# Separate buffers for the final residual-and-norm stage of the expert layer, with a smaller second gather-line pool

A Trainium2 kernel in Tile, reviewed for correctness before it was run.

## The reference

~~~python
import jax
import jax.numpy as jnp
from jax import lax
import numpy as np
D_MODEL = 1024
BATCH = 1
SEQ = 1024
DEPTH = 1
EPS = 1e-6
HG_HEADS = 8
HG_DK = 128
HG_DV = D_MODEL // HG_HEADS
HG_KW = HG_HEADS * HG_DK
HG_VW = HG_HEADS * HG_DV
HG_CHUNK = 32
CONV_WIDTH = D_MODEL
CONV_K = 31
IN_SIZES = (HG_KW, HG_KW, HG_VW, HG_VW, CONV_WIDTH, CONV_WIDTH, D_MODEL, D_MODEL)
IN_SPLITS = tuple(int(s) for s in np.cumsum(IN_SIZES)[:-1])
N_IN = sum(IN_SIZES)
PEER_HEADS = 8
PEER_NKEYS = 128
PEER_EXPERTS = PEER_NKEYS * PEER_NKEYS
PEER_DQ = 256
PEER_TOPK = 16
PEER_BLOCK = 128
kernel_name = 'hybrid_hgrn2_conformer_peer_adaln'
def rms_norm(x, g):
    xf = x.astype(jnp.float32)
    y = xf * lax.rsqrt(jnp.mean(xf * xf, axis=-1, keepdims=True) + EPS)
    return (y * g.astype(jnp.float32)).astype(x.dtype)
def layer_norm(x, g, b):
    xf = x.astype(jnp.float32)
    mu = jnp.mean(xf, axis=-1, keepdims=True)
    xc = xf - mu
    y = xc * lax.rsqrt(jnp.mean(xc * xc, axis=-1, keepdims=True) + EPS)
    return (y * g.astype(jnp.float32) + b.astype(jnp.float32)).astype(x.dtype)
def hgrn2_chunkwise(q, k, v, logf):
    B, S, H, dk = q.shape
    dv = v.shape[-1]
    n = S // HG_CHUNK
    def to_chunks(t):
        return t.reshape(B, n, HG_CHUNK, H, t.shape[-1]).transpose(1, 0, 3, 2, 4)
    causal = jnp.tril(jnp.ones((HG_CHUNK, HG_CHUNK), dtype=bool))
    def step(state, inp):
        qt, kt, vt, lt = inp
        bcum = jnp.cumsum(lt, axis=2)
        rel = bcum[:, :, :, None, :] - bcum[:, :, None, :, :]
        decay = jnp.exp(jnp.where(causal[:, :, None], rel, -jnp.inf))
        scores = jnp.einsum('bhtk,bhsk,bhtsk->bhts', qt, kt, decay)
        o = jnp.einsum('bhts,bhsv->bhtv', scores, vt)
        o = o + jnp.einsum('bhtk,bhkv->bhtv', qt * jnp.exp(bcum), state)
        blast = bcum[:, :, -1:, :]
        state = (jnp.exp(blast[:, :, 0, :])[..., None] * state
                 + jnp.einsum('bhsk,bhsv->bhkv', kt * jnp.exp(blast - bcum), vt))
        return state, o
    s0 = jnp.zeros((B, H, dk, dv), jnp.float32)
    _, o = lax.scan(step, s0, (to_chunks(q), to_chunks(k), to_chunks(v), to_chunks(logf)))
    return o.transpose(1, 0, 3, 2, 4).reshape(B, S, H, dv)
def causal_depthwise_conv(u, w, b):
    y = lax.conv_general_dilated(
        u, w[:, None, :].astype(u.dtype), window_strides=(1,),
        padding=((CONV_K - 1, 0),), dimension_numbers=('NWC', 'WIO', 'NWC'),
        feature_group_count=u.shape[-1])
    return y + b
def peer_layer(h, w_q, sub_keys, u_tab, v_tab):
    B, S, D = h.shape
    T = B * S
    hf = h.reshape(T, D)
    q = (hf @ w_q).reshape(T, PEER_HEADS, 2, PEER_DQ // 2)
    s = jnp.einsum('thpd,hpnd->thpn', q, sub_keys)
    sc, idx = lax.top_k(s, PEER_TOPK)
    cand = (sc[:, :, 0, :, None] + sc[:, :, 1, None, :]).reshape(T, PEER_HEADS, PEER_TOPK * PEER_TOPK)
    cidx = (idx[:, :, 0, :, None] * PEER_NKEYS + idx[:, :, 1, None, :]).reshape(T, PEER_HEADS, PEER_TOPK * PEER_TOPK)
    top_sc, pos = lax.top_k(cand, PEER_TOPK)
    eidx = jnp.take_along_axis(cidx, pos, axis=-1)
    gate = jax.nn.softmax(top_sc.astype(jnp.float32), axis=-1).astype(h.dtype)
    nb = T // PEER_BLOCK
    def block(args):
        hb, eb, gb = args
        act = jax.nn.gelu(jnp.einsum('thkd,td->thk', u_tab[eb], hb), approximate=False)
        return jnp.einsum('thk,thkd->td', gb * act, v_tab[eb])
    y = lax.map(block, (hf.reshape(nb, PEER_BLOCK, D),
                        eidx.reshape(nb, PEER_BLOCK, PEER_HEADS, PEER_TOPK),
                        gate.reshape(nb, PEER_BLOCK, PEER_HEADS, PEER_TOPK)))
    return y.reshape(B, S, D)
def setup_inputs(seed: int = 0) -> dict:
    key = jax.random.key(seed)
    ks = jax.random.split(key, 24)
    L = DEPTH
    def nrm(k, shape, scale):
        return jax.random.normal(k, shape, jnp.float32) * scale
    return {
        'x': nrm(ks[0], (BATCH, SEQ, D_MODEL), 1.0),
        'c': nrm(ks[1], (BATCH, D_MODEL), 1.0),
        'ada_w': nrm(ks[2], (L, D_MODEL, 6 * D_MODEL), 0.5 * D_MODEL ** -0.5),
        'ada_b': nrm(ks[3], (L, 6 * D_MODEL), 0.02),
        'norm1_g': 1.0 + nrm(ks[4], (L, D_MODEL), 0.02),
        'w_in': nrm(ks[5], (L, D_MODEL, N_IN), D_MODEL ** -0.5),
        'lb_logits': nrm(ks[6], (L + 1, HG_KW), 0.5),
        'hg_norm_g': 1.0 + nrm(ks[7], (L, HG_VW), 0.02),
        'w_a': nrm(ks[8], (L, HG_VW, D_MODEL), HG_VW ** -0.5),
        'conv_w': nrm(ks[9], (L, CONV_K, CONV_WIDTH), CONV_K ** -0.5),
        'conv_b': nrm(ks[10], (L, CONV_WIDTH), 0.02),
        'conv_ln_g': 1.0 + nrm(ks[11], (L, CONV_WIDTH), 0.02),
        'conv_ln_b': nrm(ks[12], (L, CONV_WIDTH), 0.02),
        'w_b': nrm(ks[13], (L, CONV_WIDTH, D_MODEL), CONV_WIDTH ** -0.5),
        'w_out': nrm(ks[14], (L, D_MODEL, D_MODEL), D_MODEL ** -0.5),
        'norm2_g': 1.0 + nrm(ks[15], (L, D_MODEL), 0.02),
        'peer_wq': nrm(ks[16], (L, D_MODEL, PEER_HEADS * PEER_DQ), D_MODEL ** -0.5),
        'peer_keys': nrm(ks[17], (L, PEER_HEADS, 2, PEER_NKEYS, PEER_DQ // 2), (PEER_DQ // 2) ** -0.5),
        'peer_u': nrm(ks[18], (L, PEER_EXPERTS, D_MODEL), D_MODEL ** -0.5),
        'peer_v': nrm(ks[19], (L, PEER_EXPERTS, D_MODEL), PEER_HEADS ** -0.5),
        'final_g': 1.0 + nrm(ks[20], (D_MODEL,), 0.02),
    }
def reference(x, c, ada_w, ada_b, norm1_g, w_in, lb_logits, hg_norm_g, w_a, conv_w, conv_b,
              conv_ln_g, conv_ln_b, w_b, w_out, norm2_g, peer_wq, peer_keys, peer_u, peer_v,
              final_g):
    B, S, D = x.shape
    lower_bounds = jnp.cumsum(jax.nn.softmax(lb_logits.astype(jnp.float32), axis=0), axis=0)
    def heads(t):
        return t.reshape(B, S, HG_HEADS, -1)
    h = x
    for l in range(DEPTH):
        ada = (jax.nn.silu(c) @ ada_w[l] + ada_b[l])[:, None, :]
        sh1, sc1, g1, sh2, sc2, g2 = jnp.split(ada, 6, axis=-1)
        u = rms_norm(h, norm1_g[l]) * (1 + sc1) + sh1
        z = u @ w_in[l]
        zq, zf, zi, zg, zca, zcb, zga, zgb = jnp.split(z, IN_SPLITS, axis=-1)
        lb = lower_bounds[l]
        f = lb + (1.0 - lb) * jax.nn.sigmoid(zf.astype(jnp.float32))
        o = hgrn2_chunkwise(heads(zq.astype(jnp.float32)), heads(1.0 - f),
                            heads(zi.astype(jnp.float32)), heads(jnp.log(f)))
        o = rms_norm(o, hg_norm_g[l].reshape(HG_HEADS, HG_DV)).reshape(B, S, HG_VW).astype(x.dtype)
        y_a = (o * jax.nn.silu(zg)) @ w_a[l]
        glu = zca * jax.nn.sigmoid(zcb)
        cv = causal_depthwise_conv(glu, conv_w[l], conv_b[l])
        cv = jax.nn.silu(layer_norm(cv, conv_ln_g[l], conv_ln_b[l]))
        y_b = cv @ w_b[l]
        merged = jax.nn.sigmoid(zga) * y_a + jax.nn.sigmoid(zgb) * y_b
        h = h + g1 * (merged @ w_out[l])
        u2 = rms_norm(h, norm2_g[l]) * (1 + sc2) + sh2
        h = h + g2 * peer_layer(u2, peer_wq[l], peer_keys[l], peer_u[l], peer_v[l])
    return rms_norm(h, final_g)
_drawn_inputs = setup_inputs
def setup_inputs(seed=0):
    import zlib
    import numpy as np
    out = dict(_drawn_inputs(seed))
    spreads = {}
    factors = {'ada_b': 3.433,
     'norm1_g': 8.0,
     'hg_norm_g': 22.152,
     'conv_b': 64.0,
     'conv_ln_g': 64.0,
     'conv_ln_b': 64.0,
     'norm2_g': 52.561,
     'final_g': 8.098}
    for name, (base, spread) in spreads.items():
        noise = np.random.default_rng([zlib.crc32(name.encode()), seed]).standard_normal(out[name].shape)
        drawn = base * np.exp(spread * noise) if base else spread * noise
        out[name] = jnp.asarray(drawn.astype(out[name].dtype))
    for name, factor in factors.items():
        out[name] = (out[name] * factor).astype(out[name].dtype)
    return out
~~~

## The kernel before

This version deadlocked:

~~~text
DeadlockException: Deadlock detected!
Tile gt_27843 (needed by I-27844, InstDMACopy from kernel.py::931) is waiting for a slot of tag 'gt' (without tag= or offset=, a tile's tag is its name) of pool 'gat0' (bufs=2); all of that tag's slots are held by gt_27790, gt_27808.
Tile gt_28127 (needed by I-28130, InstDMACopy from kernel.py::718) is waiting for a slot of tag 'gt' (without tag= or offset=, a tile's tag is its name) of pool 'gat1' (bufs=4); all of that tag's slots are held by gt_27799, gt_27845, gt_28006, gt_28076.
If the tiles on a line above must be live at the same time, raise bufs= for their tag or give some of them another tag.
  line 1067, in kernel: with _tile.TileContext(nc, schedule_with_timeline_sim=True) as tc:
~~~

Parts that the change does not touch are left out, as marked.

~~~python
from collections import deque
from contextlib import ExitStack
import numpy as np
import concourse.bass as bass
from concourse import mybir
F32 = mybir.dt.float32
F32R = mybir.dt.float32r
BF16 = mybir.dt.bfloat16
I32 = mybir.dt.int32
U32 = mybir.dt.uint32
AF = mybir.ActivationFunctionType
OP = mybir.AluOpType
AX = mybir.AxisListType
PSUM = bass.MemoryType.PSUM
P = 128
S = 1024
D = 1024
KB = D // P
EPS = 1e-6
TAPS = 31
HALO = TAPS - 1
HEADS = 8
TOPK = 16
NKEYS = 128
T = 512
NB = T // P
CHUNKS = S // T
PASSES = [([0, 1, 2], 3), ([4, 5, 6], 2)]
WIDE = 3
DENSE = [b for bs, nu in PASSES for b in bs[:nu]]
MIXED = [b for bs, nu in PASSES for b in bs[nu:]]
GATHERED = [3, 7]
IGRP = 8
TG = 16
LAG = 2
AHEAD = 2
RATE_PICK = 0.6
RATE_GATHER = 0.2
HASTE = 1.05
LATER = 300
SOONER = 300
REC_BUFS = 2
NORM_RATE = 0.5
NORM_AT = 1
END_WAIT = 12
ACC = 2
REC_RATE = 1.4
GL_BUFS = 4
BEATS = 2
GAT_BUFS = 2
GAT_MORE = 4
VRAW = 3
TAP_RATE = 0.9
ADA_RATE = 0.15
ROWS = [TOPK // (a + 1) for a in range(TOPK)]
NCAND = sum(ROWS)
LEVELS = [64, 32, 16, 8, 4, 2]
NEG = -3.0e38
LBMIN = 2.0 ** -63
SEL = 4
def bcast_row(ap, n):
    return bass.AP(tensor=ap.tensor, offset=ap.offset, ap=[[0, P], [1, n]])
class Side:
    def __init__(self):
        self.jobs = []
    def start(self, gen, rate):
        self.jobs.append([gen, rate, 0.0, 0])
        return self.jobs[-1]
    def tick(self, tc=None, later=0):
        if tc:
            tc.cur_priority += later
        for job in list(self.jobs):
            job[2] += job[1]
            while job[2] >= 1:
                job[2] -= 1
                job[3] += 1
                if next(job[0], self) is self:
                    self.jobs.remove(job)
                    break
        if tc:
            tc.cur_priority -= later
    def drain(self, n=None):
        while self.jobs and n != 0:
            for _ in self.jobs.pop(0)[0]:
                pass
            n = n and n - 1
    def until(self, ready):
        while not ready():
            for job in list(self.jobs):
                next(job[0], None)
def layer_kernel(tc, a, out):
    def tile_pool(name, bufs, **kw):
        return tc.tile_pool(name=name, bufs=bufs, reuse_waits="tile", **kw)
    nc = tc.nc
    side, rec, norm, tail = Side(), Side(), Side(), Side()
    taps, due = deque(), [0.0]
    def work_taps(n):
        while n and taps:
            f, *args = taps.popleft()
            f(*args)
            n -= 1
    beats, seen = deque(maxlen=BEATS), [0]
    def tick():
        code = nc.cur_bb.bb.instructions
        n = len(code)
        for i in range(n - 1, seen[0] - 1, -1):
            if code[i].engine == mybir.EngineType.DVE:
                beats.append(code[i].name)
                break
        side.tick(tc, LATER)
        if len(beats) == BEATS:
            for ins in code[n:]:
                if ins.engine == mybir.EngineType.DVE:
                    tc.add_manual_dep(ins, beats[0], mybir.DependencyInfo(
                        mybir.DependencyClass.NoSync, mybir.DependencyReason.DATA), reason="pace")
        rec.tick(tc, -SOONER)
        norm.tick(tc, -SOONER)
        tail.tick()
        due[0] = min(due[0] + TAP_RATE, 2.0)
        work_taps(int(due[0]))
        due[0] -= int(due[0])
        seen[0] = len(code)
    ctx = ExitStack()
    with ctx:
        def pool(name, bufs, space=None, right=False):
            kw = {"space": space} if space else {}
            if right:
                kw["side"] = "right"
            return ctx.enter_context(tile_pool(name=name, bufs=bufs, **kw))
        const = pool("const", 1)
        dram = pool("dram", 1, bass.MemoryType.DRAM)
        small = pool("small", 2)
        ctx_gps = ctx.enter_context(ExitStack())
        spare = [ctx_gps.enter_context(tile_pool(name="gps", bufs=1, space=PSUM, side="right"))]
        turn = [0, 0]
        def bank():
            turn[0] += 1
            return spare[turn[0] % len(spare)].tile([P, 4, P], F32, name="gps")
        def cload(name, shape, dt=F32, where=const):
            t = where.tile(shape, dt, name=name)
            nc.sync.dma_start(t, a[name])
            return t
        ident = cload("ident", [P, P])
        iota = cload("iota", [P, P])
# ... lines 145 to 148 left out
        lmask = const.tile([P, len(LEVELS) + 1, 64], mybir.dt.int8, name="lmask8")
        with tile_pool(name="mask", bufs=1) as mp:
            nc.vector.tensor_copy(lmask, cload("lmask", [P, len(LEVELS) + 1, 64], I32, mp))
        meanw = const.tile([P, P], F32, name="meanw")
        nc.vector.memset(meanw, 1.0 / D)
        state = const.tile([P, HEADS, P], F32, name="state")
        nc.vector.memset(state, 0.0)
        def rstd_of(ssq, n, scale, tag):
            m = small.tile([P, n], F32, name=tag + "m")
            nc.vector.tensor_scalar(m, ssq, scale, EPS, op0=OP.mult, op1=OP.add)
            t = small.tile([P, n], F32, name=tag + "t")
            r = small.tile([P, n], F32, name=tag + "r")
# ... lines 161 to 169 left out
        lb = const.tile([P, KB], F32, name="lb")
        lbc = const.tile([P, KB], F32, name="lbc")
        lmx = small.tile([P, KB], F32, name="lmx")
        le = small.tile([P, 2, KB], F32, name="le")
# ... lines 174 to 182 left out
        rows = dram.tile([8, D], F32, name="rows")
        SH1, A1, G1, SH2, A2, G2 = range(6)
        def ada(js, cols=None):
            with tile_pool(name="ada", bufs=2, side="right") as ap_:
                cT = cload("cT", [P, KB], where=ap_)
                cs = ap_.tile([P, KB], F32, name="cs", bufs=1)
                nc.scalar.activation(cs, cT, AF.Sigmoid)
                nc.vector.tensor_mul(cs, cs, cT)
                csb = ap_.tile([P, KB, P], F32, name="csb", bufs=1)
                nc.vector.tensor_copy(csb, cs[:, :, None].to_broadcast([P, KB, P]))
                for j in js:
                    v, hf = divmod(j, 2)
                    hs = slice(512 * hf, 512 * hf + 512)
                    b = ap_.tile([P, 512], F32, name="adab")
                    nc.sync.dma_start(b, bcast_row(a["ada_b"][512 * j:512 * j + 512], 512))
                    if v in (A1, A2):
                        g = ap_.tile([P, 512], F32, name="adag")
                        nc.sync.dma_start(g, bcast_row(a["norm1_g" if v == A1 else "norm2_g"][hs], 512))
                    ps = bank().rearrange("p x i -> p (x i)")
                    for kh in range(2):
                        w = ap_.tile([P, 4, 512], F32, name="adaw", bufs=3 if cols else 2)
# ... lines 204 to 207 left out
                    r = ap_.tile([P, 512], F32, name="adar")
# ... lines 209 to 211 left out
                    if cols:
                        ps = bank()
                        for x in range(4):
                            nc.tensor.transpose(ps[:, x], r[:, P * x:P * x + P], ident)
                        nc.vector.tensor_copy(cols[v][:, 4 * hf:4 * hf + 4], ps[:, :, 0])
                    else:
                        nc.sync.dma_start(rows[v:v + 1, hs], r[0:1])
        def row(where, i, name, bufs=1):
            t = where.tile([P, D], F32, name=name, bufs=bufs)
# ... lines 221 to 225 left out
        def transpose_split(pp, src, hi, lo, b):
            for k0 in range(0, KB, 4):
                ps = pp.tile([P, 4, P], F32, name="hps")
# ... lines 229 to 232 left out
        h1d = dram.tile([S, D], F32, name="h1d")
        u2d = dram.tile([S, D], F32, name="u2d")
        mbd = dram.tile([P, KB, S], F32, name="mbd")
        sgd = dram.tile([P, KB, S], F32, name="sgd")
        cvd = dram.tile([P, KB, S], F32, name="cvd")
        ogd = dram.tile([P, KB, S], F32, name="ogd")
        u2s = dram.tile([len(PASSES), 2, P, KB, P * WIDE], F32, name="u2s")
        wd = dram.tile([S // TG, P, NKEYS, TG], F32, name="wd")
        GQ, GF, GI, GG, GCA, GCB, GGA, GGB = range(8)
        class Mm:
            def __init__(self, mc, plan):
                self.wp = mc.enter_context(tile_pool(name="wp", bufs=4))
                self.acc = mc.enter_context(tile_pool(name="acc", bufs=ACC, space=PSUM))
                self.hps = mc.enter_context(tile_pool(name="hps", bufs=6 - ACC, space=PSUM))
                spare.append(mc.enter_context(tile_pool(name="gpx", bufs=1, space=PSUM)))
# ... lines 248 to 251 left out
            def prepare(self):
                if self.plan:
# ... lines 254 to 256 left out
                    for k in range(2):
                        raw = self.wp.tile([P, 4, 256], F32, name="raw", bufs=2)
                        nc.sync.dma_start(raw, a[name][i][:, 4 * k:4 * k + 4])
                        hi = self.wp.tile([P, 4, 256], F32R, name="whi")
                        lo = self.wp.tile([P, 4, 256], F32R, name="wlo")
# ... lines 262 to 282 left out
            def feat(self, w, m, act):
                s = slice(P * m, P * m + P)
                ps = self.acc.tile([P, T], F32, name="acc")
# ... lines 286 to 288 left out
            def tok(self, ws, bs, act):
                ps = self.acc.tile([P, 2, 256], F32, name="acc")
# ... lines 291 to 294 left out
        def normed(M, where, raw):
            for b in range(S // P):
                xt = where.tile([P, D], F32, name="xt", bufs=2)
                nc.sync.dma_start(xt, a["x"][P * b:P * b + P])
                xn = where.tile([P, D], F32, name="xn", bufs=2)
                ssq = small.tile([P, 1], F32, name="ssq")
# ... lines 301 to 303 left out
                for k0 in range(0, KB, 4):
                    ps = M.hps.tile([P, 4, P], F32, name="hps")
# ... lines 306 to 315 left out
        def gate(M, where, u, sec, g, dst):
            wg = M.weights("w_in", 4 * sec + g)
            sg = where.tile([P, 2, S], F32, name="sgo")
# ... lines 319 to 322 left out
        def conv_in(M, cp, u, g):
            wb = M.weights("w_in", 4 * GCB + g)
            sg = cp.tile([P, 2, S], F32, name="sg")
# ... lines 326 to 329 left out
            for m in range(2):
                while len(taps) > TAPS * (GL_BUFS - 1):
                    work_taps(1)
                gl = cp.tile([P, HALO + S], F32, name="gl", bufs=GL_BUFS)
# ... lines 334 to 340 left out
        def tap(cp, gl, ys, cb, j):
            if j == 0:
                ys.append(cp.tile([P, S], F32, name="y", bufs=2))
# ... lines 344 to 350 left out
        def conv_norm(M, cp, c, ch):
            cv = []
            for k in range(KB):
                cv.append(cp.tile([P, T], F32, name="cv", bufs=KB + 1))
# ... lines 355 to 357 left out
            ps = M.hps.tile([P, T], F32, name="hps")
            for k in range(KB):
                nc.tensor.matmul(ps, meanw, cv[k], start=k == 0, stop=k == KB - 1)
            mean = cp.tile([P, T], F32, name="mean")
            nc.scalar.activation(mean, ps, AF.Copy)
            yield
            ps = M.hps.tile([P, T], F32, name="hps")
            for k in range(KB):
                nc.vector.tensor_sub(cv[k], cv[k], mean)
                sq = cp.tile([P, T], F32, name="sq", bufs=2)
# ... lines 368 to 370 left out
            vv = cp.tile([P, T], F32, name="sq", bufs=2)
# ... lines 372 to 380 left out
            for k in range(KB):
                y = cv[k]
                nc.vector.scalar_tensor_tensor(y, y, vecs[:, 1, k:k + 1], rs, op0=OP.mult, op1=OP.mult)
                sq = cp.tile([P, T], F32, name="sq", bufs=2)
                nc.scalar.activation(sq, y, AF.Sigmoid, bias=vecs[:, 2, k:k + 1])
                nc.vector.scalar_tensor_tensor(y, y, vecs[:, 2, k:k + 1], sq, op0=OP.add, op1=OP.mult)
                ch[0].append(cp.tile([P, T], F32R, name=f"chi{k}"))
                ch[1].append(cp.tile([P, T], F32R, name="cv", bufs=KB + 1))
                split(ch[0][k], ch[1][k], y)
                yield
        def conv_out(M, cp, c, ch):
            for g in range(4):
                wy = M.weights("w_b", g)
                for m in range(2):
                    d = mbd[:, 2 * g + m, T * c:T * c + T]
                    sg = cp.tile([P, T], F32, name="sgb")
# ... lines 397 to 399 left out
        def merge(M, where, c, mg):
            ts = slice(T * c, T * c + T)
            with tile_pool(name="mgt", bufs=2) as mt:
                og = ([mt.tile([P, T], F32R, name=f"oghi{k}", bufs=1) for k in range(KB)], [])
                raw = [mt.tile([P, T], F32, name="oglo", bufs=KB + 1) for _ in range(KB)]
                for k in range(KB):
                    nc.sync.dma_start(raw[k], ogd[:, k, ts])
                for k in range(KB):
                    og[1].append(mt.tile([P, T], F32R, name="oglo", bufs=KB + 1))
                    split(og[0][k], og[1][k], raw[k])
                for g in range(4):
                    wy = M.weights("w_a", g)
                    for m in range(2):
                        k = 2 * g + m
                        sg = mt.tile([P, T], F32, name="sg2")
                        nc.sync.dma_start(sg, sgd[:, k, ts])
                        mb = mt.tile([P, T], F32, name="mb")
# ... lines 417 to 420 left out
        def out_norm(M, c, mg, u2):
            with tile_pool(name="on", bufs=2) as mt:
                grow, arow, shrow = (row(mt, v, f"row{v}") for v in (G1, A2, SH2))
                h = mt.tile([P, NB, D], F32, name="h", bufs=1)
                ssq = [small.tile([P, 2], F32, name=f"ssq{b}") for b in range(NB)]
# ... lines 426 to 435 left out
                for p in range(2):
                    ws = [M.weights("w_out", 2 * p), M.weights("w_out", 2 * p + 1)]
                    cs = slice(512 * p, 512 * p + 512)
                    for b in range(NB):
                        r = slice(T * c + P * b, T * c + P * b + P)
                        xt = mt.tile([P, 512], F32, name="xr")
# ... lines 442 to 459 left out
        def project(M, hp, g, u):
            q = hp.tile([P, 2, T], F32, name="q", bufs=2)
# ... lines 462 to 464 left out
            f = hp.tile([P, 2, T], F32, name="f", bufs=2)
# ... lines 466 to 470 left out
            v = hp.tile([P, NB, 256], F32, name="v", bufs=2)
# ... lines 472 to 474 left out
            zg = hp.tile([P, NB, 256], F32, name="zg", bufs=2)
# ... lines 476 to 481 left out
        def recurs(M, hp, c, u, between):
            scanm = hp.tile([P, P], F32, name="scanm")
# ... lines 484 to 490 left out
        def recur(M, hp, g, c, z, scanm):
            q, f, v, zg = z
            shape = [P, 2, T]
            bc = hp.tile(shape, F32, name="bc")
            e = hp.tile(shape, F32, name="e", bufs=REC_BUFS)
            k = hp.tile(shape, F32, name="k")
# ... lines 497 to 503 left out
            sc = hp.tile([P, 2, NB, P], F32, name="sc")
            def ch(t, m, b):
                return t[:, m, P * b:P * b + P]
            for m in range(2):
                ps = M.hps.tile([P, NB, P], F32, name="hps")
# ... lines 509 to 512 left out
            for li, h in reversed(list(enumerate(LEVELS + [1]))):
                e = hp.tile(shape, F32, name="e", bufs=REC_BUFS)
                qk = hp.tile(shape, F32, name="qk", bufs=REC_BUFS)
# ... lines 516 to 533 left out
                ps = M.hps.tile([P, 2, NB, 64], F32, name="hps")
# ... lines 535 to 546 left out
            e = hp.tile(shape, F32, name="e", bufs=REC_BUFS)
            qk = hp.tile(shape, F32, name="qk", bufs=REC_BUFS)
# ... lines 549 to 552 left out
            el = small.tile([P, 2, NB], F32, name="el")
# ... lines 554 to 560 left out
            for m in range(2):
                ps = M.hps.tile([P, NB, P], F32, name="hps")
# ... lines 563 to 566 left out
            o = hp.tile([P, NB, 256], F32, name="o")
            for m in range(2):
                h = 2 * g + m
                ps = M.hps.tile([P, NB, P], F32, name="hps")
                for b in range(NB):
# ... lines 572 to 574 left out
                    pu = M.hps.tile([P, P], F32, name="hps")
# ... lines 576 to 581 left out
            hrow = hp.tile([P, 256], F32, name="hrow")
# ... lines 583 to 585 left out
            ssq = small.tile([P, 2 * NB], F32, name="hssq")
# ... lines 587 to 593 left out
        def recur_end(M, hp, g, o, c):
            for _ in range(END_WAIT):
                yield
            for m in range(2):
                ps = M.hps.tile([P, NB, P], F32, name="hps")
# ... lines 599 to 601 left out
                og = hp.tile([P, T], F32, name="og")
# ... lines 603 to 610 left out
        def ask(M, c, u2):
            with tile_pool(name="ask", bufs=2, side="right") as rt:
                keys = rt.tile([P, 2 * HEADS, NKEYS], F32, name="keys", bufs=1)
                nc.sync.dma_start(keys, a["keysT"])
                sv = [peer.tile([P, 2 * HEADS, TOPK], F32, name=f"sv{b}") for b in range(NB)]
                si = [peer.tile([P, 2 * HEADS, TOPK], mybir.dt.uint16, name=f"si{b}") for b in range(NB)]
                for h in range(HEADS):
                    w = M.weights("wq", h)
                    for m in range(2):
                        l = 2 * h + m
                        qt = rt.tile([P, T], F32, name="qt")
                        nc.scalar.activation(qt, M.feat(w, m, u2), AF.Copy)
                        ps = M.hps.tile([P, NB, P], F32, name="hps")
                        for b in range(NB):
                            nc.tensor.matmul(ps[:, b], qt[:, P * b:P * b + P], keys[:, l], start=True, stop=True)
                        st = rt.tile([P, NB, P], F32, name="st")
                        nc.scalar.activation(st, ps, AF.Copy)
                        for b in range(NB):
                            wk = rt.tile([P, P], F32, name="wk")
# ... lines 630 to 633 left out
        def select(sp, b, sv, si):
            n = HEADS * TOPK
            tab = sp.tile([P, 2, TOPK, SEL * TOPK], BF16, name="tab")
            for x in range(2):
                nc.scalar.activation(tab[:, x], tri[:, x, :, None].to_broadcast([P, TOPK, SEL * TOPK]), AF.Copy)
            fi = sp.tile([P, 2 * HEADS, TOPK], BF16, name="fi")
            nc.vector.tensor_copy(fi, si)
            s4 = sv.rearrange("p (h x) k -> p h x k", x=2)
            cand = sp.tile([P, HEADS, NCAND], F32, name="cand")
# ... lines 643 to 652 left out
            ts = sp.tile([P, HEADS, TOPK], F32, name="ts")
            pos = sp.tile([P, HEADS, TOPK], U32, name="pos")
            for h in range(HEADS):
                wk = sp.tile([P, NCAND], F32, name="wk2", bufs=2)
                topk(ts[:, h], pos[:, h], cand[:, h], wk)
                yield
            tx = sp.tile([P, HEADS, TOPK], F32, name="tx")
            nc.vector.tensor_sub(tx, ts, ts[:, :, 0:1].to_broadcast([P, HEADS, TOPK]))
            nc.scalar.activation(ts, tx, AF.Exp)
            pf = sp.tile([P, n], BF16, name="pf")
            nc.vector.tensor_copy(pf, pos.rearrange("p h k -> p (h k)"))
            yield
            ij = peer.tile([P, 2, n], F32, name=f"ij{own(b)}")
# ... lines 666 to 669 left out
            def lookup(dst, one, x, hs):
                ix = sp.tile([P, TOPK, SEL, TOPK], BF16, name="ix")
# ... lines 672 to 679 left out
            for x in range(HEADS // SEL):
                hs = slice(SEL * x, SEL * x + SEL)
                cs = slice(m * x, m * x + m)
                ge = sp.tile([P, TOPK + 1, m], BF16, name="ge")
                nc.vector.memset(ge[:, TOPK], 0.0)
                nc.vector.tensor_tensor(ge[:, :TOPK], rows(pf[:, cs]), tab[:, 0], op=OP.is_ge)
                one = sp.tile([P, TOPK, m], BF16, name="one")
# ... lines 687 to 689 left out
                col = sp.tile([P, m], BF16, name="col")
# ... lines 691 to 698 left out
            sm = small.tile([P, HEADS], F32, name="sm")
            nc.vector.tensor_reduce(sm, ts, axis=AX.X, op=OP.add)
            nc.vector.reciprocal(sm, sm)
            gate = peer.tile([P, HEADS, TOPK], F32, name=f"gate{own(b)}")
# ... lines 703 to 705 left out
        def numbers(ij):
            n = HEADS * TOPK
            ei = gats[0].tile([P, n], I32, name="ei", bufs=2)
            ef = gats[0].tile([P, n], F32, name="ef", bufs=1)
# ... lines 710 to 712 left out
        def line():
            turn[1] += 1
            return gats[turn[1] % len(gats)].tile([P, D], F32, name="gt")
        def gathered(table, ei, j):
            gt = line()
            nc.gpsimd.indirect_dma_start(out=gt, out_offset=None, in_=a[table],
                                         in_offset=bass.IndirectOffsetOnAxis(ap=ei[:, j:j + 1], axis=0))
            return gt
        def gather_u(b):
# ... lines 722 to 726 left out
            ut = gats[0].tile([P, D], F32, name="ut", bufs=1)
            nc.sync.dma_start(ut, u2d[P * b:P * b + P])
            act = gats[0].tile([P, n], F32, name="act", bufs=1)
# ... lines 730 to 733 left out
                yield
            nc.scalar.activation(act, act, AF.Gelu)
            nc.vector.tensor_mul(gate, gate, act)
            weighed.add(b)
        def gather_v(b):
            y = gats[0].tile([P, D], F32, name="yg", bufs=1)
            ei, w = number[b], picked[b][1]
            for j in range(HEADS * TOPK):
                gt = gathered("peer_v", ei, j)
                if j == 0:
                    nc.vector.tensor_scalar(y, gt, w[:, 0:1], None, op0=OP.mult)
                else:
                    nc.vector.scalar_tensor_tensor(y, gt, w[:, j:j + 1], y, op0=OP.mult, op1=OP.add)
                yield
            while not fin:
                yield
            nc.vector.tensor_mul(y, y, fin["grow"])
            yield from finish(b, y)
        def spread(sp, b, ij, w):
            ps = bank()
            for x, src in enumerate((ij[:, 0], ij[:, 1], w)):
                nc.tensor.transpose(ps[:, x], src, ident)
            tr = sp.tile([P, 3, P], F32, name="tr")
            nc.vector.tensor_copy(tr, ps[:, :3])
            yield
            hot = out_ = wt = None
            for n in range(P // 4 + 2):
                if out_:
                    ps, c = out_
                    if c % TG == 0:
                        wt = sp.tile([P, NKEYS, TG], F32, name="wt")
                    nc.scalar.activation(wt[:, :, c % TG:c % TG + 4], ps.rearrange("p x i -> p i x"), AF.Copy)
                    if c % TG == TG - 4:
                        nc.sync.dma_start(wd[(P * b + c) // TG], wt)
                    out_ = None
                if hot:
                    oj, oi, c = hot
                    ps = bank()
                    for x in range(4):
                        nc.tensor.matmul(ps[:, x], oj[:, x], oi[:, x], start=True, stop=True)
                    out_, hot = (ps, c), None
                if n < P // 4:
                    oj = sp.tile([P, 4, P], F32, name="oj", bufs=2)
                    oi = sp.tile([P, 4, P], F32, name="oi", bufs=2)
                    for x in range(4):
                        t = 4 * n + x
                        nc.scalar.activation(oj[:, x], iota, AF.Abs, bias=tr[:, 1, t:t + 1], scale=-1.0)
                        nc.vector.tensor_scalar(oi[:, x], iota, tr[:, 0, t:t + 1], tr[:, 2, t:t + 1],
                                                op0=OP.is_equal, op1=OP.mult)
                    nc.scalar.activation(oj, oj, AF.Relu, bias=1.0, scale=-1.0)
                    hot = oj, oi, 4 * n
                if n <= P // 4:
                    yield
            done.add(b)
        done, weighed, picked, number, fin, gats = set(), set(), {}, {}, {}, []
        def pick(res):
            sp = ctx.enter_context(tile_pool(name="spr", bufs=1, side="right"))
            for c in range(CHUNKS):
                blocks = range(NB * c, NB * c + NB)
                for b in sorted(blocks, key=lambda b: (b not in MIXED, b not in GATHERED or c, b)):
                    while b not in res:
                        yield
                    with tile_pool(name="sel", bufs=1, side="right") as sl:
                        picked[b] = yield from select(sl, b, *res[b])
                gats.append(ctx.enter_context(tile_pool(
                    name=f"gat{c}", bufs=GAT_MORE if c else GAT_BUFS, side="right")))
                for b in sorted(blocks, key=lambda b: (b in MIXED, b)):
                    if b not in GATHERED:
                        while b in MIXED and b not in weighed:
                            yield
                        yield from spread(sp, b, *picked[b])
        def gather():
            first, later = GATHERED[0], GATHERED[1:]
            yield from gather_u(first)
            v = gather_v(first)
            for _ in v:
                yield
                if picked.keys() >= set(MIXED):
                    break
            for b in MIXED:
                yield from gather_u(b)
            yield from v
            for b in later:
                yield from gather_u(b)
                yield from gather_v(b)
        def dense(fc):
            n = P * WIDE
            lag = AHEAD + LAG
            end = len(PASSES) * NKEYS
            yps = fc.enter_context(tile_pool(name="yps", bufs=1, space=PSUM))
            ups = fc.enter_context(tile_pool(name="ups", bufs=1, space=PSUM))
            dp = fc.enter_context(tile_pool(name="dp", bufs=2))
            up = fc.enter_context(tile_pool(name="up", bufs=2))
            fin["grow"] = row(dp, G2, "g2row")
            fin["fg"] = dp.tile([P, D], F32, name="fg", bufs=1)
            nc.sync.dma_start(fin["fg"], bcast_row(a["final_g"], D))
            raw_u, raw_v, cut_u, cut_v, acts, wg, ws, u2, ys = ({} for _ in range(9))
            def cut(pool, raw, name, shape, bufs=2):
                hi = pool.tile(shape, F32R, name=name + "hi", bufs=bufs)
                lo = pool.tile(shape, F32R, name=name + "lo", bufs=bufs)
                split(hi, lo, raw)
                return hi, lo
            def cut_half(s, kh):
                if s < end:
                    cut_u[s, kh] = cut(up, raw_u[s][:, 4 * kh:4 * kh + 4], "u", [P, 4, P], 4)
            def tokens(p):
                m = P * PASSES[p][1]
                for kh in range(2):
                    u2[kh] = up.tile([P, 2, 4, n], F32R, name=f"u2{kh}", bufs=1)
                    for x in range(2):
                        nc.sync.dma_start(u2[kh][:, x, :, :m].bitcast(F32), u2s[p, x, :, 4 * kh:4 * kh + 4, :m])
            def dots(s):
                m = P * PASSES[s // NKEYS][1]
                ps = ups.tile([P, n], F32, name="ups")
                for kh in range(2):
                    hi, lo = cut_u.pop((s, kh))
                    for k in range(4):
                        o = ps[:, :m]
                        nc.tensor.matmul(o, hi[:, k], u2[kh][:, 0, k, :m], start=kh + k == 0, stop=False)
                        nc.tensor.matmul(o, hi[:, k], u2[kh][:, 1, k, :m], start=False, stop=False)
                        nc.tensor.matmul(o, lo[:, k], u2[kh][:, 0, k, :m], start=False, stop=kh + k == 4)
                        if k == 1:
                            tick()
                    cut_half(s + 2, kh)
                    tick()
                acts[s] = dp.tile([P, n // TG, TG], F32, name="act", bufs=AHEAD + 2)
                nc.scalar.activation(acts[s][:, :m // TG], ps[:, :m].rearrange("p (b t) -> p b t", t=TG), AF.Gelu)
            def weigh(s):
                m = P * PASSES[s // NKEYS][1] // TG
                w = wg[s // IGRP][:, :, s % IGRP]
                nc.vector.tensor_mul(w[:, :m], w[:, :m], acts.pop(s)[:, :m])
                hi = dp.tile([P, n], F32R, name="whi", bufs=LAG + 1)
                lo = dp.tile([P, n], F32R, name="wlo", bufs=LAG + 1)
                split(hi.rearrange("p (b t) -> p b t", t=TG), lo.rearrange("p (b t) -> p b t", t=TG), w)
                ws[s] = hi, lo
            def add(s):
                p, i = divmod(s, NKEYS)
                whi, wlo = ws.pop(s)
                vhi, vlo = cut_v.pop(s)
                first, last = i == 0, i == NKEYS - 1
                for x, b in enumerate(PASSES[p][0]):
                    r = slice(P * x, P * x + P)
                    if first:
                        ys[x] = [yps.tile([P, 512], F32, name=f"y{x}{dh}") for dh in range(2)]
                    for dh in range(2):
                        c = slice(512 * dh, 512 * dh + 512)
                        nc.tensor.matmul(ys[x][dh], whi[:, r], vhi[:, c], start=first, stop=False)
                        nc.tensor.matmul(ys[x][dh], whi[:, r], vlo[:, c], start=False, stop=False)
                    for dh in range(2):
                        c = slice(512 * dh, 512 * dh + 512)
                        nc.tensor.matmul(ys[x][dh], wlo[:, r], vhi[:, c], start=False, stop=last)
                    if last:
                        y = line()
                        for dh in range(2):
                            c = slice(512 * dh, 512 * dh + 512)
                            nc.vector.tensor_mul(y[:, c], ys[x][dh], fin["grow"][:, c])
                        side.start(finish(b, y), 0.5)
                    else:
                        tick()
            for s in range(-IGRP, end + lag):
                if s == -IGRP:
                    tokens(0)
                j = s - AHEAD + IGRP - 2
                if 0 <= j < end and j % IGRP == 0:
                    blocks = PASSES[j // NKEYS][0]
                    i = j % NKEYS
                    if i == 0:
                        side.until(lambda: done.issuperset(blocks))
                    t0 = P * blocks[0] // TG
                    wg[j // IGRP] = dp.tile([P, n // TG, IGRP, TG], F32, name="wgrp")
                    nc.sync.dma_start(wg[j // IGRP], wd[t0:t0 + n // TG, :, i:i + IGRP].rearrange(
                        "b p i t -> p b i t"))
                j = s + 4
                if 0 <= j < end:
                    raw_u[j] = up.tile([P, KB, P], F32, name="uraw", bufs=2)
                    nc.sync.dma_start(raw_u[j], a["peer_uT"][j % NKEYS])
                j = s - lag + 3
                if 0 <= j < end:
                    i = j % NKEYS
                    raw_v[j] = dp.tile([P, D], F32, name="vraw", bufs=VRAW)
                    nc.sync.dma_start(raw_v[j], a["peer_v"][P * i:P * i + P])
                if s == -1:
                    for x in range(4):
                        cut_half(x // 2, x % 2)
                j = s - lag + 1
                if 0 <= j < end:
                    cut_v[j] = cut(dp, raw_v.pop(j), "v", [P, D])
                if 0 <= s < end:
                    if s and s % NKEYS == 0:
                        tokens(s // NKEYS)
                    dots(s)
                if 0 <= s - AHEAD < end:
                    weigh(s - AHEAD)
                if s - lag >= 0:
                    add(s - lag)
        def finish(b, y):
            ht = line()
            nc.sync.dma_start(ht, h1d[P * b:P * b + P])
            yield
            nc.vector.tensor_add(y, y, ht)
            yield
            ssq = small.tile([P, 1], F32, name="fssq")
            nc.scalar.activation(ht, y, AF.Square, accum_out=ssq)
            yield
            r = rstd_of(ssq, 1, 1.0 / D, "rs")
            nc.vector.scalar_tensor_tensor(y, y, r, fin["fg"], op0=OP.mult, op1=OP.mult)
            nc.sync.dma_start(out[P * b:P * b + P], y)
        res = {}
        plan = [("w_in", 4 * sec + g) for g in range(4) for sec in (GCB, GCA, GGB, GGA)]
        plan += [("w_in", 4 * sec + g) for g in range(4) for sec in (GQ, GF, GI, GG)]
        def whole(name, n=4):
            return [(name, g) for g in range(n)]
        heads = plan[16:]
        later = whole("w_a") + whole("w_out") + whole("wq", 8)
        plan += whole("w_b") + later + heads + whole("w_b") + later
        with ExitStack() as mc:
            M = Mm(mc, plan)
            u1p, u0c = mc.enter_context(ExitStack()), ExitStack()
            pools = (u0c.enter_context(tile_pool(name="u0p", bufs=1, side="right")),
                     u1p.enter_context(tile_pool(name="u1p", bufs=1)))
            def tiles(where, names):
                return [where.tile([P, KB, T], F32R, name=n) for n in names]
            u = [tiles(p, ("uhi", "ulo")) for p in pools]
            with tile_pool(name="un", bufs=1) as un:
                raw = un.tile([P, KB, S], F32, name="rawx")
                normed(M, un, raw)
                cols = {v: un.tile([P, KB], F32, name=f"col{v}") for v in (SH1, A1)}
                for _ in ada((2, 3, 0, 1), cols):
                    pass
                side.start(ada((4, 5, 6, 7, 8, 9, 10, 11)), ADA_RATE)
                modulate(raw, u, cols)
            cvc = ExitStack()
            cp = cvc.enter_context(tile_pool(name="cv", bufs=1, side="right"))
            for g in range(4):
                conv_in(M, cp, u, g)
                gate(M, cp, u, GGB, g, mbd)
                gate(M, cp, u, GGA, g, sgd)
            side.drain()
            def rest(c):
                with tile_pool(name="u2p", bufs=1) as up:
                    u2 = tiles(up, ("u2hi", "u2lo"))
                    with tile_pool(name="mgp", bufs=1) as gp:
                        mg = tiles(gp, ("mhi", "mlo"))
                        merge(M, gp, c, mg)
                        out_norm(M, c, mg, u2)
                    if c:
                        side.until(lambda: len(picked) == NB)
                    res.update(ask(M, c, u2))
            u1d = dram.tile([2, P, KB, T], F32, name="u1d")
            for x in range(2):
                nc.sync.dma_start(u1d[x], u[1][x].bitcast(F32))
            u1p.close()
            with tile_pool(name="hg", bufs=1) as hp:
                ch = []
                def between(g):
                    if g == NORM_AT:
                        work_taps(len(taps))
                        cvc.close()
                        ch.append(u0c.enter_context(tile_pool(name="cn", bufs=1, side="right")))
                        ch.append([])
                        norm.start(conv_norm(M, *ch[:1], 0, ch[1]), NORM_RATE)
                recurs(M, hp, 0, u[0], between)
                norm.drain()
                conv_out(M, ch[0], 0, ch[1])
                u0c.close()
                rec.drain()
                tail.drain()
            peer = pool("peer", 1, right=True)
            rest(0)
            picks = side.start(pick(res), RATE_PICK)
            gathers = side.start(gather(), RATE_GATHER)
            with tile_pool(name="hg", bufs=1) as hp:
                with tile_pool(name="u1q", bufs=1) as up:
                    u1 = tiles(up, ("u1hi", "u1lo"))
                    for x in range(2):
                        nc.sync.dma_start(u1[x].bitcast(F32), u1d[x])
                    recurs(M, hp, 1, u1, lambda g: None)
                with tile_pool(name="cn", bufs=1) as cp:
                    ch = []
                    for _ in conv_norm(M, cp, 1, ch):
                        tick()
                    conv_out(M, cp, 1, ch)
                    rec.drain()
                    tail.drain()
            rest(1)
        with ExitStack() as fc:
            steps, blocks = HEADS * TOPK, [b for bs, nu in PASSES for b in bs]
            total = S // P * (1 + HEADS + 1 + 3 * HEADS // SEL + 1) + len(blocks) * (P // 4 + 2)
            picks[1] = (total - picks[3]) / (7 * (NKEYS - 6)) * HASTE
            total = steps * (len(MIXED) + 2 * len(GATHERED))
# ... lines 1024 to 1026 left out
def prepare(i):
# ... lines 1028 to 1053 left out
    d["tri"] = np.tile(np.stack([starts, np.arange(TOPK)]).astype(f), (P, 1, 1))
    d["iota"] = np.tile(np.arange(P, dtype=f), (P, 1))
    return {k: np.ascontiguousarray(v) for k, v in d.items()}
def kernel(**inputs):
# ... lines 1058 to 1063 left out
    for name, v in arrays.items():
        args[name] = nc.dram_tensor(f"in_{name}_dram", v.shape, mybir.dt.from_np(v.dtype), kind="ExternalInput").ap()
    out = nc.dram_tensor("out_0_dram", (S, D), F32, kind="ExternalOutput").ap()
# ... lines 1067 to 1071 left out
~~~

## The change

The closing stage (`finish`) of each token block of the dense phase used to draw its two row buffers from `line()`, the pools that also hold gathered expert rows, and the two row buffers locked each other out. The change gives `finish` its own buffers in the dense phase's pool: `yf` with two slots for the scaled expert sum and `hf` with one slot for the residual row. `line()` then serves only the indirect gathers. `GAT_MORE` drops from 4 to 3 to pay for part of the added SBUF.

~~~diff
--- before.py
+++ after.py
@@ -47,9 +47,9 @@
 REC_RATE = 1.4
 GL_BUFS = 4
 BEATS = 2
 GAT_BUFS = 2
-GAT_MORE = 4
+GAT_MORE = 3
 VRAW = 3
 TAP_RATE = 0.9
 ADA_RATE = 0.15
 ROWS = [TOPK // (a + 1) for a in range(TOPK)]
@@ -823,8 +823,9 @@
             yps = fc.enter_context(tile_pool(name="yps", bufs=1, space=PSUM))
             ups = fc.enter_context(tile_pool(name="ups", bufs=1, space=PSUM))
             dp = fc.enter_context(tile_pool(name="dp", bufs=2))
             up = fc.enter_context(tile_pool(name="up", bufs=2))
+            fin["pool"] = dp
             fin["grow"] = row(dp, G2, "g2row")
             fin["fg"] = dp.tile([P, D], F32, name="fg", bufs=1)
             nc.sync.dma_start(fin["fg"], bcast_row(a["final_g"], D))
             raw_u, raw_v, cut_u, cut_v, acts, wg, ws, u2, ys = ({} for _ in range(9))
@@ -882,9 +883,9 @@
                     for dh in range(2):
                         c = slice(512 * dh, 512 * dh + 512)
                         nc.tensor.matmul(ys[x][dh], wlo[:, r], vhi[:, c], start=False, stop=last)
                     if last:
-                        y = line()
+                        y = fin["pool"].tile([P, D], F32, name="yf", bufs=2)
                         for dh in range(2):
                             c = slice(512 * dh, 512 * dh + 512)
                             nc.vector.tensor_mul(y[:, c], ys[x][dh], fin["grow"][:, c])
                         side.start(finish(b, y), 0.5)
@@ -926,9 +927,9 @@
                     weigh(s - AHEAD)
                 if s - lag >= 0:
                     add(s - lag)
         def finish(b, y):
-            ht = line()
+            ht = fin["pool"].tile([P, D], F32, name="hf", bufs=1)
             nc.sync.dma_start(ht, h1d[P * b:P * b + P])
             yield
             nc.vector.tensor_add(y, y, ht)
             yield
~~~

## The check

The check is the build for the chip, then a run in the instruction-level simulator with its race detector on. The run must end, and the outputs must be finite and agree with the reference within bounds. The ways it can end:

A. it passes
B. a data race: two accesses to the same memory (SBUF, PSUM or DRAM) that nothing orders, a PSUM bank conflict among them
C. a semaphore race: a wait that different increments can meet, or an increment or clear that is not ordered with a wait and can change what the wait sees
D. deadlock or hang: instructions wait on each other for ever, whether the build finds the cycle, the simulator stops, or the run times out
E. NaN or inf turns up in an output or on the way
F. wrong values: finite, but they differ from the reference by more than the check allows
G. a read of memory that was never written or still holds another tile's data, or an access out of bounds
H. the build refuses the kernel: no space, an operand or instruction that the hardware rules do not allow, or a check of the builder such as low-precision accumulation
I. the chip stops the program with an error

## The review, before the run

**The old cycle.** The three `y` tiles at the end of pass 0 held both `gat0` slots and one `gat1` slot, while `finish` wanted its `ht` from the same tag. Now `line()` is called only by `gathered`. Gather lines are consumed in order by one chain, so 2 and 3 slots cannot block each other.

**`yf`, two slots for three blocks.** `add(127)` emits three `yf` tiles with no tick between them. The third multiply therefore waits until `finish(0)` has stored its block, and `finish(0)` is traced later. This is safe only if nothing in `finish(0)` waits on that multiply.

The pacing edge to `beats[0]` is the danger, so the ticks after `add(127)` matter (rate 0.5, a step every second tick):
- Tick 2 emits the `hf` load, with no DVE work.
- Tick 4 emits `tensor_add`; `beats[0]` is the `cut_half(134, 0)` subtract.
- Tick 6 emits the Square on ScalarE, which is unpaced.
- Tick 8 is the first tick of `dots(133)` and emits rstd, scale and store. The beats are `weigh(130)` and `cut_v[130]`, so `beats[0]` is `weigh(130)`.

`cut_half(134, 0)` needs the slot of `(132, 0)`. `weigh(130)` needs the `whi`/`wlo` slot of step 127. Both are freed by matmuls that do not touch `yf`.

`cut_v[130]` does depend on the third multiply, through `add(128)` for x=2 and the `y20`/`y21` banks. The margin is one beat. It assumes that the hidden `split` puts work on VectorE. If it did not, `beats[0]` at tick 8 would be the third multiply itself.

**`hf`, one slot.** `hf` is written in trace order. Each is freed by its own Square, which needs its own `y` and load. `finish(0)` goes first, then 1, then 2.

`finish(3)` from the gather job could slip in ahead. The id spacing in the deadlock message implies roughly one gather step per three ticks, so its `tensor_add` would still be paced before `cut_v[130]`.

**End of pass 1.** Blocks 4, 5 and 6 should be finished by a drain in the hidden tail, without ticks and so without pacing. A pending `finish(7)` takes `hf` first but waits only on gathers.

**`fin`.** `while not fin` now opens on `fin["pool"]`. No tick runs before `grow` and `fg` are set, so no key is missing. `dp` must remain open through the drain, since `finish` now calls `fin["pool"].tile`.

**SBUF space, the place that deserves the least trust.** Bytes per partition:
- `dp` was 76800 and is now 89088 (+12288).
- `up` is 49152, `spr` 17920 and `gat0` 18432.
- `gat1` falls to 12288, but `sel` (about 14848) is open in the same place during dense for chunk 1, so `sel` sets the peak.

These sum to 189440. The Trainium skill's SBUF page gives about 208 KiB usable, leaving about 23400 for `const`, `small` and `peer`. Estimates are 7400, 1400 and 13800, the last if the hidden `own(b)` yields five names. That is about 22600, so it fits by under 1 KiB. Six names would overflow. With `GAT_MORE = 4` the limit would be about 21900, which explains the reduction.

**Checked and safe.**
- PSUM is unchanged: six `yps` banks, one `ups`, one `gps`.
- `fssq` and the `rs` tiles (two slots) are released in order.
- Each `yf` is fully written by two 512-column multiplies before it is read, and `hf` by a whole-row DMA.
- The arithmetic in `finish` is the same, so numerics do not move.
- Ordering on `h1d` and `out` follows tracked tile and DRAM accesses.
- Pass 1 reads only `:m` of `u2` and of `act`, which is what was written.

The earlier version never ran, so some risk remains in code this change does not touch.

Chances: A 64%, B 2%, C 1%, D 12%, E 1%, F 5%, G 2%, H 12%, I 1%.

Forecast: A

## The result

The version passed the check.

## Why

**The earlier deadlock shows what had to go.** The message gives `gt_27790`, `gt_27799` and `gt_27808`, each nine numbers apart. In `add`, one `last` block makes six matmuls, one tile and two `tensor_mul`, which is nine. That matches the three `y = line()` tiles of one pass's last step: blocks x=0 and x=2 in `gat0`, and x=1 in `gat1`.

Line 931 is the load in `finish`, so the waiter `gt_27843` is an `ht`, later in code than those holders. It and `gt_27845` are two numbers apart, as a tile plus its load would give. The natural reading is the loads of x=0 and x=1.

In that case the load for x=0 waits for a `gat0` slot held by `y` of x=0 and x=2. The `y` of x=0 is released only after the store at the end of that same `finish`. The `finish` of x=1 has its `ht` slot, but its `fssq` must be first written after that of x=0. Had it gone on, it would have freed slots of `gat1`, not of `gat0`.

**The cut that removes it.** `y` and `ht` now come from `fin["pool"]` as `yf` and `hf`, so `line()` is called only by `gathered` in the printed code. Neither side can now hold the other's slots.

**Three `yf` tiles, two slots.** The third multiply stands in code before `finish` of x=0 but needs that block's slot, so it waits for its store. Nothing on the path to that store may wait for the third multiply.
- The job has rate 0.5, so its four parts are traced at ticks 2, 4, 6 and 8 after `add(127)`.
- The ticks of the next step are four in `dots(132)` and three in `add(128)`. Tick 8 is the first of `dots(133)`.
- If the hidden `split` uses VectorE, the two beats at tick 8 are `weigh(130)` and `cut_v[130]`. The edge goes to `beats[0]`, that is `weigh(130)`.
- `weigh(130)` needs the `whi`/`wlo` slots of step 127 (`bufs=LAG + 1`, three), freed by the matmuls of `add(127)`, which touch no `yf`.

**The small slip that would break it (not run).** One tick later, `beats[0]` is `cut_v[130]`. That has two slots and needs the matmuls of `add(128)` for x=2 to end. They wait for banks that the third multiply still has to read. The final scale of x=0 would then be ordered behind its own consequence. A rate of 0.4 would put that part near tick 10. Three slots for `yf` would remove the dependence, for another 4096 bytes per partition.

**`hf`, one slot.** Its first writes follow code order. Each is freed by its own block's `activation(ht, y, AF.Square, ...)`, which needs that block's `y` and load and one of the two `fssq` slots, which earlier blocks free in order.

**Last pass.** Its final `add` is the last loop trip, so no tick follows in the loop. The remaining work should be drained without pacing edges; that tail is left out.

**Space.** `yf` and `hf` add 12288 bytes per partition, and `GAT_MORE = 3` gives back 4096 in `gat1`. The build accepted the total.

**Not settled.** The pass does not show how many bytes remain, where `finish(3)` falls among the other jobs, or whether `GAT_MORE = 4` would also have fitted. It does not show what `gt_28006` and `gt_28076` were.

## On a chip

No run on a chip is shown, so a simulator pass leaves speed open, and with it the cost of holding back the matmuls of `add(128)` for x=2 until the first block is stored. The gathers are issued from `nc.gpsimd`, and the Trainium skill's DMA page says such descriptors are built by GpSimd cores, which some VectorE modes can hold up; that bears on timing and was not measured here.

## The review in hindsight

The forecast was right, and the deciding step was the tick count for `yf`. It did not stop at "three tiles, two slots" but asked which instruction `beats[0]` names when the final scale is traced. It found `weigh(130)` rather than `cut_v[130]`, and said what each of them waits for. It also named its assumption that the hidden `split` works on VectorE.

Two places are weaker. The SBUF sum ends "under 1 KiB" on estimates for `const`, `small` and `peer`; the pass confirms that it fits, but not the margin.

The gather pace of "one gather step per three ticks" is taken from id spacing without the count written out, so its conclusion about `finish(3)` is not closed by a line.

Its account of the old cycle is correct. It leaves out why the `finish` of x=1, with a slot in hand, could not go on: the order of first writes to `fssq`. The lock on `gat0` stands without that point.

## What to carry to other kernels

When one tag serves two jobs and each keeps its tile until later work of its own, count the slots at the moment both want more. A long-lived result and the scratch tile needed to finish it should not draw on the same few slots, as the deadlocked version did.
If the new tag has fewer slots than tiles traced in a row, list everything on the path to the first release, added ordering edges included. Then check that none of it waits for the tile that has no slot.
